# A change to a kernel

A Trainium2 kernel in raw Bass. Each change is traced through the code before it is run; then its result is given, and at the end why.

## The inputs

From the reference program:

~~~python
D_MODEL = 1024
BATCH = 1
SEQ = 256
DEPTH = 1
RET_HEADS = 4
RET_DK = 256
RET_DV = 512
RET_CHUNK = 128
RET_QK_W = RET_HEADS * RET_DK
RET_V_W = RET_HEADS * RET_DV
ATT_GROUPS = ((128, 1), (512, 4), (2048, 16))
N_ATT_GROUPS = len(ATT_GROUPS)
ATT_HEADS_PER_GROUP = 4
ATT_HEAD_DIM = 128
ATT_GROUP_W = ATT_HEADS_PER_GROUP * ATT_HEAD_DIM
N_ATT_HEADS = N_ATT_GROUPS * ATT_HEADS_PER_GROUP
REL_BUCKETS = 32
REL_MAX_DIST = 2048
D_FF = 4 * D_MODEL
N_BRANCHES = 2
RMS_EPS = 1e-6
GN_EPS = 1e-5
ROPE_BASE = 10000.0
IN_SIZES = ([RET_QK_W, RET_QK_W, RET_V_W, RET_V_W]
            + [ATT_GROUP_W] * (3 * N_ATT_GROUPS)
            + [D_MODEL] * N_BRANCHES)
IN_COLS = sum(IN_SIZES)
IN_OFFSETS = [sum(IN_SIZES[:i + 1]) for i in range(len(IN_SIZES) - 1)]
DEPTH_2 = 2
MLA_HEADS = 8
MLA_NOPE = 64
MLA_ROPE = 32
MLA_V = 64
MLA_Q_RANK = 256
MLA_KV_RANK = 128
Q_BLOCK = 128
POS_MAX_OFFSET = 4096
MLSTM_HEADS = 4
MLSTM_DH = 64
MLSTM_CHUNK = 64
M_INIT = -1e30
TOP_K = 2
def setup_inputs(seed=0):
    out = dict(first_inputs(seed))
    for name, value in second_inputs(seed + 1).items():
        if name != "x":
            out[name + "_2"] = value
    return out
def setup_inputs(seed=0):
    import zlib
    import numpy as np
    out = dict(_drawn_inputs(seed))
    spreads = {}
    factors = {'norm1_g': 3.435,
     'ret_gn_g': 5.767,
     'ret_gn_b': 5.675,
     'norm2_g': 2.747,
     'mla_q_norm_2': 8.0,
     'mla_kv_norm_2': 8.0,
     'mlstm_norm_2': 8.0,
     'ssd_conv_b_2': 8.0,
     'ssd_d_2': 8.0,
     'ssd_norm_2': 6.902,
     'router_group_b_2': 8.0,
     'router_expert_b_2': 7.161}
    for name, (base, spread) in spreads.items():
        noise = np.random.default_rng([zlib.crc32(name.encode()), seed]).standard_normal(out[name].shape)
        drawn = base * np.exp(spread * noise) if base else spread * noise
        out[name] = __import__('jax').numpy.asarray(drawn.astype(out[name].dtype))
    for name, factor in factors.items():
        out[name] = (out[name] * factor).astype(out[name].dtype)
    return out
~~~

## The kernel

This version passes the check below. Parts that the changes do not touch are left out, as marked.

~~~python
from contextlib import ExitStack
import concourse.bass as bass
import numpy as np
from concourse import mybir
F32 = mybir.dt.float32
F32R = mybir.dt.float32r
I32 = mybir.dt.int32
ALU = mybir.AluOpType
ACT = mybir.ActivationFunctionType
AX = mybir.AxisListType
P = 128
S = 256
TOK = S // P
D = 1024
KC = D // P
NT = 512
# ... lines 17 to 20 left out
BUCKETS, MAX_DIST = 32, 2048
FF_TILES = 4096 // NT
LAYERS = 2
MH, NOPE, ROPE, MV = 8, 64, 32, 64
QD = NOPE + ROPE
LH, LDH = 4, 64
SH, SP_, SG, SN = 4, 64, 2, 128
CONV = 5
XBC = SH * SP_ + 2 * SG * SN
XBC_CH = XBC // P
# ... lines 31 to 33 left out
ROW_B, ROW_LO = 32, 64
NEG = -1e30
UNIT = 1024
SLOTS = 4
RAW = 8
PIECE = 2
UP = 4
# ... lines 41 to 59 left out
L_UQ = L_UKV + 1
L_REST = L_UQ + 2
N_POS2 = 3 * UP
L_OUT = L_REST + N_POS2
# ... lines 64 to 78 left out
T_LAYERS = T_MLP + 2 * FF_TILES
LT_X = 0
LT_MLA = LT_X + 4
LT_OUT = LT_MLA + 2
LT_X2 = LT_OUT + 8
LT_MOE = LT_X2 + 4
LT = LT_MOE + 2 * EXPERTS
# ... lines 86 to 105 left out
IN2 = {"cq": 0, "ckv": 256, "kr": 384, "mg": 416, "dt": 432, "xbc": 512, "z": 1280,
# ... lines 107 to 121 left out
def program(nc, A):
    ctx = ExitStack()
    with ctx:
# ... lines 125 to 128 left out
        def sem(name):
            return ctx.enter_context(nc.semaphore(name))
# ... lines 131 to 141 left out
        arena = sb("arena", [P, 20480])
        scr = sb("scr", [P, 2, 384])
        sm = sb("sm", [P, 896])
        pos_i = sb("pos_i", [P, TOK], I32)
        G = pb("G", [P, 2, NT])
        AC = pb("AC", [P, 4, NT])
        T = pb("T", [P, 2, NT])
        AC_tok = AC[:, :, :].rearrange("p (t c) n -> p t (c n)", t=TOK)
        raw_landed = [sem("raw_landed%d" % s) for s in range(RAW // PIECE)]
# ... lines 151 to 166 left out
        unit_used = sem("unit_used")
# ... lines 168 to 208 left out
        g_free = sem("g_free")
# ... lines 210 to 215 left out
        sx_T = sem("sx_T")
        sx_out = sem("sx_out")
        rows_T = sem("rows_T")
        rows_out = sem("rows_out")
        mmax_ready = sem("mmax_ready")
        meT_ready = sem("meT_ready")
# ... lines 222 to 256 left out
        q_ready = sem("q_ready")
        ms_ready = sem("ms_ready")
        meT_out = sem("meT_out")
        mo_out = sem("mo_out")
        mo_ready = sem("mo_ready")
        lrow_ready = sem("lrow_ready")
# ... lines 263 to 268 stand in the diff
        lnum_out = sem("lnum_out")
        lmul_ready = sem("lmul_ready")
        lqk_ready = sem("lqk_ready")
        lstm_ready = sem("lstm_ready")
        x2_ready = sem("x2_ready")
        logits_out = sem("logits_out")
# ... lines 275 to 301 left out
        P2 = arena[:, 0:5120].rearrange("p (t n) -> p t n", t=TOK)
        HB = arena[:, 5120:7168].rearrange("p (t n) -> p t n", t=TOK)
        WK = 7168
# ... lines 305 to 309 left out
        scan = [arena[:, a:a + 4 * P] for a in (17664, 19488)]
# ... lines 311 to 313 left out
        row2 = {n: mod[:, a:b] for n, (a, b) in ROW2.items()}
        V2 = mod[:, ROWS2 + 8:ROWS2 + 8 + 1024].rearrange("p (t n) -> p t n", t=TOK)
        cvw = sm[:, 400:436]
        cv_w, cv_b = cvw[:, 0:30].rearrange("p (c k) -> p c k", k=CONV), cvw[:, 30:36]
# ... lines 318 to 321 left out
        Q = arena[:, WK:WK + 1536].rearrange("p (t n) -> p t n", t=TOK)
        KF = arena[:, WK + 1536:WK + 3072].rearrange("p (t n) -> p t n", t=TOK)
        mqT = arena[:, WK + 3096:WK + 5144].rearrange("p (h s) -> p h s", s=S)
        mkT = arena[:, WK + 5144:WK + 7192].rearrange("p (h s) -> p h s", s=S)
        me = arena[:, WK + 7192:WK + 8216].rearrange("p (b t s) -> p b t s", b=2, t=TOK)
        meT = arena[:, WK + 8216:WK + 9240].rearrange("p (b n) -> p b n", b=2)
        mmax, mnm, mden, mrden = sm[:, 64:80], sm[:, 80:96], sm[:, 96:112], sm[:, 112:128]
        lw = arena[:, WK + 3096:WK + 5144].rearrange("p (j t s) -> p j t s", j=4, t=TOK)
        lqkT = [HB[:, c // 2, 512 + c % 2 * S:512 + (c % 2 + 1) * S] for c in range(4)]
        lnum = arena[:, WK + 7192:WK + 8232].rearrange("p (h t d n) -> p h t d n", h=LH, t=TOK, d=2)
        cen = arena[:, WK + 8240:WK + 8752]
        csq = arena[:, WK + 8752:WK + 9264]
        lfloor, lden = [sm[:, a:a + 16].rearrange("p (h t d) -> p h t d", h=LH, t=TOK) for a in (160, 176)]
        xpad = arena[:, WK:WK + 1560].rearrange("p (c s) -> p c s", c=XBC_CH)
        xc = arena[:, WK + 1560:WK + 3096].rearrange("p (c s) -> p c s", c=XBC_CH)
        XT = arena[:, WK:WK + 512].rearrange("p (t n) -> p t n", t=TOK)
# ... lines 338 to 345 stand in the diff
        bst = sm[:, 208:304].rearrange("p (k n) -> p k n", n=6)
        mv = sm[:, 304:336].rearrange("p (k n) -> p k n", n=2)
        comb = sm[:, 336:368]
        lsum = sm[:, 72:80]
        wt4 = sm[:, 496:500]
# ... lines 351 to 372 left out
        def done(n):
            return n + SLOTS
        @block.sync
        def _(sp):
            def piece(at, s):
                src = A["w_stream"][at] if isinstance(at, int) else A["w_stream"][bass.ds(at, 1), :, :].rearrange("o p n -> p (o n)")
                sp.dma_start(w_raw[:, s * PIECE:(s + 1) * PIECE, :].rearrange("p u n -> p (u n)"), src).then_inc(raw_landed[s], 16)
# ... lines 380 to 388 left out
            for (_, kind, k), (at, _, _) in zip(rounds, rounds[1:]):
# ... lines 390 to 398 left out
                if at == 2:
# ... lines 400 to 402 left out
            with sp.Fori(ADA_BEFORE[-1] + 1, UNITS // RAW) as i:
                for s in range(n_ring):
                    sp.wait_ge(lo_ready, i * RAW + PIECE * (s + 1) - RAW)
# ... lines 406 to 411 left out
        def _(pool):
            pool.memset(mod[:, 2 * D:], 0.0).then_inc(mod_cleared_b, 1)
            def lo(n, k, width):
                pool.wait_ge(hi_ready, n + (k + 1))
                for a in range(0, UNIT, width):
# ... lines 417 to 423 stand in the diff
            with pool.Fori(0, U_LAYERS // RAW) as i:
                lo_round(i * RAW, UNIT // 2)
            ahead = L_OUT + SLOTS
            with pool.Fori(0, LAYERS) as l:
# ... lines 428 to 440 stand in the diff
                    lo_round(i * RAW + n, UNIT // 2)
        @block.scalar
        def _(act):
            def hi(n, k):
                if isinstance(n, int):
                    landed = (ring_round((n + k) // RAW) + 1) * 16
                else:
                    landed = n * (16 // RAW) + (k // RAW + N_ADA + 1) * 16
                act.wait_ge(raw_landed[k % RAW // PIECE], landed)
                act.wait_ge(unit_used, n + k + 1)
                act.activation(w_hi[:, k % SLOTS, :], w_raw[:, k % RAW, :], ACT.Copy).then_inc(hi_ready, 1)
            def his(a, b, n=0):
                for k in range(a, b):
                    hi(n, k)
            def turn_hi(n, dst, c0, nch, free=None):
                for t in range(TOK):
                    act.wait_ge(t_ready, n + t + 1)
                    if free is not None and t == 0:
                        act.wait_ge(unit_used, free)
                    act.activation(dst[:, c0:c0 + nch, t * P:(t + 1) * P],
                                   T[:, t, 0:nch * P].rearrange("p (c n) -> p c n", n=P), ACT.Copy).then_inc(t_hi, 1)
# ... lines 462 to 472 left out
            def turn_hi_x(n, t):
                for b in range(2):
                    act.wait_ge(t_ready, n + b + 1)
                    act.activation(xT_hi[:, 4 * b:4 * b + 4, t * P:(t + 1) * P],
                                   T[:, b, :].rearrange("p (c n) -> p c n", n=P), ACT.Copy).then_inc(t_hi, 1)
            def activate(kind, n_done):
                act.wait_ge(unit_used, n_done)
# ... lines 480 to 483 left out
            def ffn_step(kind, e, last, n, k, t, ndown):
# ... lines 485 to 487 left out
                ahead = ndown + UP if e < last - 1 else 2 * ndown
# ... lines 489 to 494 left out
            def mod_rows(i):
                act.wait_ge(mod_sum, i + 1)
                v = ADA_ORDER[i]
                act.activation(mod[:, v * D:(v + 1) * D].rearrange("p (b n) -> p b n", b=2), G[:, :, :], ACT.Copy).then_inc(mod_out, 1)
# ... lines 499 to 504 left out
            for h in range(N_AH):
                act.wait_ge(bias_row, h + 1)
                act.activation(bias_vec[:, h, :], row_banks[h % len(row_banks)], ACT.Copy).then_inc(bias_rows_out, 1)
# ... lines 508 to 525 left out
            for j in range(N_RET_IN + 1):
                his(U_RET_IN + UP * (j + 1), U_RET_IN + UP * (j + 2))
                if 1 <= j <= 4:
                    for tk in range(TOK):
                        act.wait_ge(rqk_ready, 2 * (j - 1) + tk + 1)
                        act.activation(qkT[:, 4 * (j - 1):4 * j, tk * P:(tk + 1) * P],
                                       T[:, tk, :].rearrange("p (c n) -> p c n", n=P), ACT.Copy).then_inc(rqk_out, 1)
                if 6 <= j < 6 + RH:
                    h = j - 6
                    act.wait_ge(ro_ready, h + 1)
                    act.activation(tile(h), AC[:, 2:4, :], ACT.Copy).then_inc(ro_out, 1)
                    root(R_GN + h, sm[:, 32 + 2 * h:34 + 2 * h])
                if 8 <= j < N_RET_IN:
                    act.wait_ge(unit_used, done(U_RET_IN + UP * (j + 1)))
# ... lines 540 to 546 left out
            def load_bias(q):
# ... lines 548 to 551 left out
                for t, (c0, n) in enumerate(((0, P), (P, S))):
                    a = S - 1 - t * P
                    src = flat[:, a:a + P * (2 * S - 1)].rearrange("h (p n) -> p h n", n=2 * S - 1)[:, :, 0:n]
                    act.dma_start(rel[g][:, :, c0:c0 + n], src).then_inc(rel_loaded[g], 16)
# ... lines 556 to 558 left out
            for p in range(-UP, N_POS):
                if p < N_POS - 1:
                    his(POS0 + p + SLOTS, POS0 + p + SLOTS + 1)
                if turn_at(p):
# ... lines 563 to 565 left out
                    act.activation(aqkT[g % 2][:, 4 * qk:4 * qk + 4, tk * P:(tk + 1) * P],
                                   T[:, n % 2, :].rearrange("p (c n) -> p c n", n=P), ACT.Copy).then_inc(aqk_out, 1)
# ... lines 568 to 578 left out
                if k is not None:
                    g, h = k // AH, k % AH
                    act.wait_ge(ao_ready, k + 1)
                    act.activation(tile(3 * g)[:, :, h * ADH:(h + 1) * ADH],
                                   AC[:, 3, 0:256].rearrange("p (t n) -> p t n", t=TOK), ACT.Copy).then_inc(ao_out, 1)
# ... lines 584 to 587 left out
                if j >= 0 and p % UP == UP - 1:
                    act.wait_ge(unit_used, done(U_GATE + UP * (j + 1)))
# ... lines 590 to 601 left out
            act.dma_start(row2["ln2_g"], A["norm_f_g"].partition_broadcast(P)).then_inc(normf_loaded, 16)
# ... lines 603 to 616 left out
            with act.Fori(0, LAYERS) as l:
# ... lines 618 to 629 left out
                act.wait_ge(g_free, l * LM + (G_CREDIT + M_LAYERS + 1))
# ... lines 631 to 638 left out
                act.activation(ea, row2["a_log"], ACT.Exp).then_inc(sp_exp, 1)
                his(L_UKV, L_REST, n)
                turn_hi(t + LT_MLA, yT_hi, 0, 3)
                his(L_REST, L_REST + 2, n)
                for tk in range(TOK):
                    act.wait_ge(unit_used, done(n + L_UQ))
                    kv = (G if tk == 0 else T)[:, :, :].rearrange("p c (h d) -> p (c h) d", d=NOPE + MV)
                    act.activation(KF[:, tk, :].rearrange("p (h d) -> p h d", d=QD)[:, :, 0:NOPE], kv[:, :, 0:NOPE], ACT.Copy)
                    act.activation(V2[:, tk, :].rearrange("p (h d) -> p h d", d=MV), kv[:, :, NOPE:], ACT.Copy).then_inc(kv_out, 1)
                his(L_REST + 2, L_REST + SLOTS, n)
                def turned(m):
                    qk, tk, hg = m // 4, m // 2 % 2, m % 2
                    act.wait_ge(mqkT_ready, l * 8 + m + 1)
                    act.activation((mqT, mkT)[qk][0:QD, 4 * hg:4 * hg + 4, tk * P:(tk + 1) * P],
                                   T[0:QD, m % 2, :].rearrange("p (c n) -> p c n", n=P), ACT.Copy).then_inc(mqkT_out, 1)
                def to_xpad(m):
                    act.wait_ge(sx_T, l * 3 + m + 1)
                    if m < 2:
                        dst, src = xpad[:, 0:4, 2 + m * P:2 + (m + 1) * P], T[:, m, :].rearrange("p (c n) -> p c n", n=P)
# ... lines 658 to 663 stand in the diff
                        his(ahead, ahead + 1, n)
                    if p in (1, 2):
                        turned(2 * p - 2)
                        turned(2 * p - 1)
                    if p == 3:
                        for m in range(4, 8):
                            turned(m)
                    if p == 4:
                        to_xpad(0)
                        to_xpad(1)
                    if p == 5:
                        to_xpad(2)
                        act.wait_ge(rows_T, l + 1)
                        act.activation(mrow, T[:, 1, 0:S], ACT.Copy).then_inc(rows_out, 1)
# ... lines 678 to 683 stand in the diff
                        if h >= 2:
                            act.wait_ge(meT_ready, l * MH + h - 1)
                        for tk in range(TOK):
# ... lines 687 to 698 stand in the diff
                for c in range(XBC_CH):
                    act.activation(xc[:, c, :], xc[:, c, :], ACT.Silu, bias=cv_b[:, c:c + 1])
                act.activation(P2[:, :, IN2["z"]:IN2["z"] + 256], P2[:, :, IN2["z"]:IN2["z"] + 256], ACT.Silu).then_inc(conv_act, 1)
                def lstm_weights(h):
                    for j in (2 * h, 2 * h + 1):
                        d = j % 2
                        act.wait_ge(lrow_ready, l * 8 + j + 1)
                        if h >= 2 and d == 0:
                            act.wait_ge(lnum_ready, l * LH + h - 1)
                        for st, a, b in spans(d):
                            i = act.activation(lw[:, j % 4, st, a:b], AC[:, d, st * S + a:st * S + b], ACT.Exp,
                                               bias=rows_p[:, st, ROW_B * d + h:ROW_B * d + h + 1])
                        i.then_inc(lexp_ready, 1)
                lstm_weights(0)
                act.wait_ge(sxt_T, l + 1)
                act.activation(XT, T[:, 0, :].rearrange("p (t n) -> p t n", t=TOK), ACT.Copy).then_inc(sxt_out, 1)
# ... lines 715 to 721 stand in the diff
                for h in range(LH):
                    if h >= 1:
                        lstm_weights(h)
                    for j in (2 * h, 2 * h + 1):
                        d = j % 2
                        c = d * SH + h
                        act.wait_ge(srow_ready, l * 8 + j + 1)
                        if h >= 2 and d == 0:
                            act.wait_ge(sy_ready, l * SH + h - 1)
                        for st, a, b in spans(d):
                            i = act.activation(sw[:, j % 4, st, a:b], (AC[:, 2, :], T[:, 1, :])[d][:, st * S + a:st * S + b], ACT.Exp,
                                               bias=ncs[:, st * 8 + c:st * 8 + c + 1])
                        i.then_inc(sexp_ready, 1)
                    if h == 0:
                        act.wait_ge(lfl_in, l + 1)
# ... lines 737 to 742 stand in the diff
                        act.wait_ge(g_free, l * LM + (G_CREDIT + M_LAYERS + N_IN2))
                        act.activation(P2[:, :, IN2["mo"]:IN2["mo"] + 256], P2[:, :, IN2["mo"]:IN2["mo"] + 256], ACT.Sigmoid).then_inc(lgate, 1)
                    if q == 1:
                        root(r + 2, sm[:, 64:72])
                        root(r + 3, sm[:, 72:76])
                    if q == 4:
                        root(r + 4, var[0])
                down_his(n, L_OUT, t + LT_OUT, 4, gate_and_roots)
# ... lines 751 to 754 left out
                his(L_MOE + 3, L_MOE + 6, n)
# ... lines 756 to 771 left out
        def _(pe):
# ... lines 773 to 776 left out
            def up_unit(n, k, u, banks):
# ... lines 778 to 784 left out
                i.then_inc(unit_used, 1)
# ... lines 786 to 788 left out
            def up_tile(n, k, u, t, banks, amid=None):
# ... lines 790 to 798 left out
                if t == TOK - 1:
                    i.then_inc(unit_used, 1)
# ... lines 801 to 807 left out
            def up_normed(n, k, banks, tn, src, ready, at):
                pe.wait_ge(ready, at + 1)
                turn_x(tn, 0, src)
                pe.wait_ge(t_lo, tn + 2)
                for u in range(UP):
                    if u == UP - 1:
                        pe.wait_ge(ready, at + 2)
# ... lines 815 to 819 left out
            def down(n, k, nch, first, last, c0=0):
                def step(c, t):
# ... lines 822 to 826 left out
                    if t == TOK - 1:
                        i.then_inc(unit_used, 1)
# ... lines 829 to 910 left out
            for j in range(N_RET_IN):
                if j == 0:
                    up_normed(0, U_RET_IN, G, T_H1, h_sb, h_ready, 0)
                else:
                    if j < 10:
                        pe.wait_ge(g_free, G_CREDIT + j - 1)
# ... lines 917 to 932 left out
            def ret_head(q):
                pe.wait_ge(y_ready, q // 2 + 1)
                if q >= 2 * RH - (N_ADA - 2):
                    pe.wait_ge(g_free, G_CREDIT + M_ATT_IN + 1)
# ... lines 937 to 941 left out
            def att_qk_turn(g, n, n_turned, n_eT):
                tk, qk = n // 2, n % 2
                pe.wait_ge(g_free, G_CREDIT + M_ATT_IN + 3 * g + 2)
# ... lines 945 to 967 left out
            def att_values(k):
                b, v = k % 2, tile(3 * (k // AH) + 2)[:, :, k % AH * ADH:(k % AH + 1) * ADH]
                pe.wait_ge(g_free, G_CREDIT + M_ATT_IN + 3 * (k // AH) + 3)
# ... lines 971 to 977 left out
            for p in range(-UP, N_POS):
                j = p // UP + 3
                if p % UP == 0 and p >= 0:
                    if j < N_ATT_IN + 2:
                        pe.wait_ge(g_free, G_CREDIT + M_ATT_IN + j - 1)
# ... lines 983 to 1010 left out
            with pe.Fori(0, LAYERS) as l:
                n = l * L_UNITS + U_LAYERS
                tb = l * LT + T_LAYERS
# ... lines 1014 to 1020 left out
                pe.wait_ge(t_lo, tb + (LT_MLA + TOK))
                pe.wait_ge(g_free, m + 1)
# ... lines 1023 to 1029 left out
                i.then_inc(unit_used, 1)
                pe.wait_ge(g_free, m + 2)
                for c in range(2):
# ... lines 1033 to 1038 left out
                    i.then_inc(unit_used, 1)
# ... lines 1040 to 1059 left out
                def conv_turn(k):
                    if k == 0:
                        pe.wait_ge(mqkT_out, l * 8 + 8)
                        pe.wait_ge(g_free, m + 3)
                    if k == 2:
                        pe.wait_ge(sx_out, l * 3 + 1)
# ... lines 1066 to 1070 left out
                def mla_scores(h):
                    if h >= 1:
                        pe.wait_ge(me_ready, l * MH + h)
# ... lines 1074 to 1076 left out
                def mla_turn(h):
                    pe.wait_ge(me_ready, l * MH + (h + 1))
                    if h >= 2:
                        pe.wait_ge(meT_out, l * MH + (h - 1))
# ... lines 1081 to 1084 left out
                    i.then_inc(meT_ready, 1)
                def mla_values(h):
                    pe.wait_ge(meT_out, l * MH + (h + 1))
                    if h >= 1:
                        pe.wait_ge(mo_out, l * MH + h)
# ... lines 1090 to 1094 left out
                    i.then_inc(mo_ready, 1)
                def mlstm_rows(h):
                    for j in (2 * h, 2 * h + 1):
                        if j >= 2:
                            pe.wait_ge(lexp_ready, l * 8 + (j - 1))
                        row(AC[:, j % 2, :], j % 2 * LH + h, (mask_f, mask_b)[j % 2]).then_inc(lrow_ready, 1)
# ... lines 1101 to 1263 left out
        def _(dve):
            dep = dve.drain
            def lo(n, dst_hi, dst_lo, c0, nch):
                for t in range(TOK):
                    dve.wait_ge(t_hi, n + t + 1)
                    s = slice(t * P, (t + 1) * P)
                    dve.tensor_tensor(dst_lo[:, c0:c0 + nch, s], T[:, t, 0:nch * P].rearrange("p (c n) -> p c n", n=P),
                                      dst_hi[:, c0:c0 + nch, s].bitcast(F32), ALU.subtract).then_inc(t_lo, 1)
# ... lines 1272 to 1277 left out
            def down_los(n, q0, q1):
                for q in range(q0, q1):
                    lo(n + 2 * q, yT_hi, yT_lo, 2 * (q % 2), 2)
# ... lines 1281 to 1375 left out
            def decayed(h):
# ... lines 1377 to 1379 left out
                dve.tensor_tensor(scr[:, h % 2, :], T[:, h % 2, 0:384], decay[:, h, :], ALU.mult).then_inc(rs_out, 1)
# ... lines 1381 to 1437 left out
            dve.wait_ge(unit_used, done(U_RET_OUT + 4 * RH))
# ... lines 1439 to 1441 left out
            for p in range(-UP, N_POS):
                k = head_at(p, 3)
                if k is not None:
# ... lines 1445 to 1447 left out
                    dve.tensor_copy(a_eT[k % 2], T[:, k % 2, 0:384]).then_inc(aeT_out, 1)
# ... lines 1449 to 1470 left out
            dve.tensor_tensor(adiff.rearrange("p (g n) -> p g n", g=3), amx.rearrange("p (g n) -> p g n", g=3),
                              aM.unsqueeze(1).to_broadcast([P, 3, 8]), ALU.subtract).then_inc(lse_diff, 1)
# ... lines 1473 to 1496 left out
            def acc_wait(n, n_done, t):
                if t == 0:
                    dve.wait_ge(acc_ready, n)
                else:
                    dve.wait_ge(unit_used, n_done)
# ... lines 1502 to 1504 left out
            for t in range(TOK):
                acc_wait(ACC_ATT, done(U_WO), t)
# ... lines 1507 to 1523 left out
            for t in range(TOK):
                acc_wait(ACC_WO, done(U_MLP), t)
# ... lines 1526 to 1571 left out
            def normed(n, t, g, b, out_sem):
                dve.scalar_tensor_tensor(x_sb[:, t, :], x_sb[:, t, :], mv[:, t, 0:1], row2[g], ALU.subtract, ALU.mult)
                inverse_root(n, t)
                dve.scalar_tensor_tensor(x_sb[:, t, :], x_sb[:, t, :], var[t], row2[b], ALU.mult, ALU.add).then_inc(out_sem, 1)
# ... lines 1576 to 1584 left out
            for t in range(TOK):
                acc_wait(ACC_MLP, done(U_LAYERS), t)
# ... lines 1587 to 1626 left out
            with dve.Fori(0, LAYERS) as l:
                n = l * L_UNITS + U_LAYERS
                tb = l * LT + T_LAYERS
# ... lines 1630 to 1636 left out
                def in_tile(j):
                    k = L_IN + (j + 1) * UP if j < 2 else L_REST + (j - 1) * UP
                    read_tile(P2[:, :, j * NT:(j + 1) * NT], (G, AC, G, AC, G)[j], n + done(k))
# ... lines 1640 to 1660 left out
                dve.wait_ge(unit_used, n + done(L_REST))
# ... lines 1662 to 1668 left out
                rope(qh[:, :, :, NOPE:NOPE + hr], qh[:, :, :, NOPE + hr:QD], t1, t2,
                     *[v.unsqueeze(2).to_broadcast([P, TOK, MH, hr]) for v in (cosM, sinM)]).then_inc(q_ready, 1)
# ... lines 1671 to 1676 left out
                dve.tensor_copy(KF.rearrange("p t (h d) -> p t h d", d=QD)[:, :, :, NOPE:QD],
                                kr.unsqueeze(2).to_broadcast([P, TOK, MH, ROPE])).then_inc(kv_ready, 1)
# ... lines 1679 to 1705 left out
                for d in range(2):
                    dve.tensor_tensor(rows_p[:, :, ROW_B * d:ROW_B * d + 4], GT[:, :, 8 * d:8 * d + 4], cs[:, :, 4 * d:4 * d + 4], ALU.subtract)
                dve.tensor_scalar(ncs.rearrange("p (t c) -> p t c", t=TOK), cs[:, :, 8:16], -1.0, None, ALU.mult)
                dve.tensor_copy(rows_p[:, :, 4:12], cs[:, :, 8:16]).then_inc(rows_w, 1)
                in_tile(2)
                def mla_max(h):
                    dve.wait_ge(ms_ready, l * MH + (h + 1))
# ... lines 1713 to 1723 stand in the diff
                    dve.wait_ge(mo_ready, l * MH + (h + 1))
# ... lines 1725 to 1774 stand in the diff
                    dve.tensor_tensor(xdt[:, :, d, :].rearrange("p t (h n) -> p t h n", h=SH), xh,
                                      SP[:, :, 8 + 4 * d:12 + 4 * d].unsqueeze(3).to_broadcast([P, TOK, SH, SP_]), ALU.mult)
                dve.wait_ge(mcol_ready, l + 1)
                col = G[:, 0, 0:TOK * P].rearrange("p (t n) -> p t n", t=TOK)
                for d in range(2):
                    i = dve.tensor_tensor(lfloor[:, :, :, d], col[:, :, ROW_B * d:ROW_B * d + 4].rearrange("p t h -> p h t"),
                                          cs[:, :, 4 * d:4 * d + 4].rearrange("p t h -> p h t"), ALU.add)
                i.then_inc(lfl_in, 1)
                for h in range(LH):
                    dve.wait_ge(lqk_ready, l * LH + (h + 1))
                    for j in (2 * h, 2 * h + 1):
                        dve.wait_ge(lexp_ready, l * 8 + (j + 1))
                        for st, a, b in spans(j % 2):
# ... lines 1788 to 1820 stand in the diff
                dve.tensor_tensor(cen2, cen2, wide(row2["mlstm_norm"]), ALU.mult)
                dep()
# ... lines 1823 to 1841 stand in the diff
                for t in range(TOK):
                    acc_wait(l * LACC + (ACC_LAYERS + 1), n + done(L_ROUTER), t)
                    residual_stats(t, (lambda: lo_x(tb + LT_X2, 0)) if t == 1 else None)
                    if t == 0:
                        dve.wait_ge(ln_rows_loaded, l * 16 + 16)
                    normed(r + 4 + t, t, "ln1_g", "ln1_b", x2_ready)
                lo_x(tb + (LT_X2 + 2), 1)
                dve.wait_ge(unit_used, n + done(L_MOE))
                dve.tensor_copy(logitsT, AC[0:EGROUPS + EXPERTS, 0, 0:S]).then_inc(logits_out, 1)
                dve.wait_ge(logits_ready, l + 1)
                dve.tensor_tensor(rlog, AC[:, 1, 0:TOK * 32].rearrange("p (t n) -> p t n", t=TOK)[:, :, 0:EGROUPS + EXPERTS], wide(row2["router_b"]), ALU.add).then_inc(g_free, 1)
                dep()
                first_max(rlog[:, :, 0:4], r_m[:, :, 0:1], r_g)
                dve.tensor_tensor(rt_e[:, :, 0:4], rlog[:, :, 0:4], r_m[:, :, 0:1].to_broadcast([P, TOK, 4]), ALU.subtract)
                dve.tensor_tensor(r_pr, rlog[:, :, 4:20].rearrange("p t (g e) -> p t g e", g=EGROUPS),
                                  r_g.unsqueeze(3).to_broadcast([P, TOK, EGROUPS, EPG]), ALU.mult)
# ... lines 1858 to 1897 left out
                for t in range(TOK):
                    acc_wait(l * LACC + (ACC_LAYERS + 2), n + done(L_UNITS), t)
# ... lines 1900 to 1920 left out
def weight_stream(a):
# ... lines 1922 to 1926 left out
    for l in range(LAYERS):
        w = a["w_in_2"][l]
        at, sizes = {}, (("cq", 256), ("ckv", 128), ("kr", 32), ("mq", 256), ("mk", 256), ("mv", 256), ("mo", 256),
# ... lines 1930 to 1951 left out
def bucket_of(dist):
    exact = BUCKETS // 2
    d = np.maximum(dist, 1).astype(np.float32)
    scale = np.float32(np.log(MAX_DIST / exact))
# ... lines 1956 to 1981 left out
    for at in (0, ROW_LO):
# ... lines 1983 to 1991 left out
def kernel(**inputs):
# ... lines 1993 to 2001 left out
    for name, src in (("norm1_g", "norm1_g"), ("norm2_g", "norm2_g"), ("norm_f_g", "norm_f_g"), ("gn_g", "ret_gn_g"), ("gn_b", "ret_gn_b")):
# ... lines 2003 to 2014 left out
    A = {n: nc.dram_tensor(n, v.shape, mybir.dt.from_np(v.dtype), kind="ExternalInput").ap() for n, v in arrays.items()}
    A["rel_scratch"] = nc.dram_tensor("rel_scratch", (N_AH, P + 1, NT), F32, kind="Internal").ap()
    A["out"] = nc.dram_tensor("out", a["x"].shape, F32, kind="ExternalOutput").ap()
# ... lines 2018 to 2020 left out
~~~

## The check

Each version is built for the chip and then run in the instruction-level simulator with its race detector on. The run must end, and the outputs must be finite and agree with the reference within bounds. A version can fail by a data race, a semaphore race, a deadlock, NaN or inf, wrong values, a read of memory that it has not written, or a refusal by the build. The simulator fills memory that was never written with NaN and refuses most reads of bytes that still belong to an earlier tile.

## Change 1, to the kernel above

~~~diff
--- before.py
+++ after.py
@@ -263,6 +263,8 @@
         q_out = sem("q_out")
         rows_w = sem("rows_w")
         scan_done = sem("scan_done")
+        pad_ready = sem("pad_ready")
+        tap_out = sem("tap_out")
         row_hi = sem("row_hi")
         row_ready = sem("row_ready")
         mcol_ready = sem("mcol_ready")
@@ -338,8 +340,7 @@
         xdt = arena[:, WK + 512:WK + 1536].rearrange("p (t d n) -> p t d n", t=TOK, d=2)
         cbs = [scr[:, :, :].rearrange("p b n -> p (b n)")[:, 0:512], arena[:, WK + 1560:WK + 2072]]
         sw = arena[:, WK + 5144:WK + 7192].rearrange("p (j t s) -> p j t s", j=4, t=TOK)
-        ys = arena[:, WK + 5144:WK + 5656].rearrange("p (t n) -> p t n", t=TOK)
-        ysq = arena[:, WK + 5656:WK + 6168].rearrange("p (t n) -> p t n", t=TOK)
+        ys, ysq = [P2[:, :, IN2[k]:IN2[k] + 256] for k in ("mq", "mk")]
         ffn_a = arena[:, WK:WK + 512].rearrange("p (t n) -> p t n", t=TOK)
         logitsT = arena[0:EGROUPS + EXPERTS, WK + 1024:WK + 1024 + S]
         moe_h = arena[:, WK + 512:WK + 1024].rearrange("p (t n) -> p t n", t=TOK)
@@ -417,7 +418,11 @@
                     cols = slice(a, a + width)
                     i = pool.tensor_tensor(w_lo[:, k % SLOTS, cols], w_raw[:, k % RAW, cols],
                                            w_hi[:, k % SLOTS, cols].bitcast(F32), ALU.subtract)
+                    if width < UNIT // 2 and a + width < UNIT:
+                        pool.drain()
                 i.then_inc(lo_ready, 1)
+                if width < UNIT // 2:
+                    pool.drain()
             def lo_round(n, width):
                 for s in range(RAW):
                     lo(n, s, width)
@@ -428,13 +433,15 @@
                 n = l * L_UNITS + U_LAYERS
                 with pool.Fori(0, ahead // RAW) as i:
                     lo_round(i * RAW + n, UNIT // 4)
-                for k in range(ahead // RAW * RAW, ahead):
+                for k in range(ahead // RAW * RAW, ahead - 1):
                     lo(n, k, UNIT // 4)
                 for j in range(2 * SH):
                     pool.wait_ge(sexp_ready, l * 8 + (j + 1))
                     for st, a, b in spans(j % 2):
                         i = pool.tensor_tensor(sw[:, j % 4, st, a:b], sw[:, j % 4, st, a:b], cbs[j // 4][:, st * S + a:st * S + b], ALU.mult)
                     i.then_inc(sw_ready, 1)
+                    if j == 3:
+                        lo(n, ahead - 1, UNIT // 4)
                 for k in range(ahead, (ahead // RAW + 1) * RAW):
                     lo(n, k, UNIT // 4)
                 with pool.Fori(ahead // RAW + 1, L_UNITS // RAW) as i:
@@ -658,6 +665,11 @@
                     else:
                         dst, src = xpad[:, 4:6, 2:2 + S], T[:, 0, :].rearrange("p (c n) -> p c n", n=S)
                     act.activation(dst, src, ACT.Copy).then_inc(sx_out, 1)
+                def mla_eT(h):
+                    act.wait_ge(meT_ready, l * MH + (h + 1))
+                    if h >= 2:
+                        act.wait_ge(mo_ready, l * MH + (h - 1))
+                    act.activation(meT[:, h % 2, :], T[:, h % 2, :], ACT.Copy).then_inc(meT_out, 1)
                 for p in range(N_POS2 + 1):
                     if p >= 1 and p != N_POS2 - 1:
                         ahead = L_REST + SLOTS + min(p - 1, N_POS2 - 2)
@@ -678,6 +690,15 @@
                         act.activation(masks_r, masks, ACT.Copy)
                         act.activation(sel_r, sel, ACT.Copy)
                         act.activation(ident_r, ident[:, :], ACT.Copy)
+                    if p == 6:
+                        act.wait_ge(pad_ready, l + 1)
+                        act.wait_ge(sx_out, l * 3 + 3)
+                        for c in range(XBC_CH):
+                            i = act.activation(xc[:, c, :], xpad[:, c, 0:S], ACT.Copy, scale=cv_w[:, c, 0:1])
+                        i.then_inc(tap_out, 1)
+                    if p == 8:
+                        act.wait_ge(unit_used, n + done(L_REST + 2 * UP))
+                        act.activation(P2[:, :, 3 * NT:4 * NT], AC[:, 0:2, :], ACT.Copy).then_inc(g_free, 1)
                     h = p - 5
                     if 0 <= h < MH:
                         act.wait_ge(mmax_ready, l * MH + h + 1)
@@ -687,12 +708,15 @@
                             i = act.activation(me[:, h % 2, tk, :], AC[:, 2, tk * S:(tk + 1) * S], ACT.Exp, scale=QD ** -0.5,
                                                bias=mnm[:, 2 * h + tk:2 * h + tk + 1], accum_out=mden[:, 2 * h + tk:2 * h + tk + 1])
                         i.then_inc(me_ready, 1)
+                    if 0 <= p - 6:
+                        mla_eT(p - 6)
                     if p == 9:
                         for tk in range(TOK):
                             act.wait_ge(lqk_T, l * TOK + tk + 1)
                             for c in range(4):
                                 i = act.activation(lqkT[c][:, tk * P:(tk + 1) * P], AC[:, tk, c * P:(c + 1) * P], ACT.Copy)
                             i.then_inc(lqk_out, 1)
+                mla_eT(MH - 1)
                 act.wait_ge(scan_done, l + 1)
                 act.activation(rowT[0:ROW_LO], mrow[0:ROW_LO], ACT.Copy).then_inc(row_hi, 1)
                 act.wait_ge(conv_done, l + 1)
@@ -715,7 +739,6 @@
                 for g in range(SG):
                     act.wait_ge(scb_ready, l * SG + g + 1)
                     act.activation(cbs[g], T[:, 1 - g, :], ACT.Copy).then_inc(scb_out, 1)
-                his(L_OUT + SLOTS - 1, L_OUT + SLOTS, n)
                 def lstm_out(h):
                     act.wait_ge(lnum_ready, l * LH + h + 1)
                     act.activation(lnum[:, h, :, :, :], G[:, 0, 0:4 * (LDH + 1)].rearrange("p (t d n) -> p t d n", t=TOK, d=2), ACT.Copy).then_inc(lnum_out, 1)
@@ -737,6 +760,8 @@
                         act.activation(lfloor, lfloor, ACT.Exp, scale=-1.0).then_inc(lfl_out, 1)
                     if h >= 1:
                         lstm_out(h - 1)
+                    if h == 1:
+                        his(L_OUT + SLOTS - 1, L_OUT + SLOTS, n)
                 lstm_out(LH - 1)
                 def gate_and_roots(q):
                     if q == 0:
@@ -1713,11 +1738,6 @@
                     dve.tensor_reduce(mmax[:, 2 * h:2 * h + 2], AC[:, 2, :].rearrange("p (t n) -> p t n", t=TOK), AX.X, ALU.max)
                     dep()
                     dve.tensor_scalar(mnm[:, 2 * h:2 * h + 2], mmax[:, 2 * h:2 * h + 2], -QD ** -0.5, None, ALU.mult).then_inc(mmax_ready, 1)
-                def mla_eT(h):
-                    dve.wait_ge(meT_ready, l * MH + (h + 1))
-                    if h >= 2:
-                        dve.wait_ge(mo_ready, l * MH + (h - 1))
-                    dve.tensor_copy(meT[:, h % 2, :], T[:, h % 2, :]).then_inc(meT_out, 1)
                 def mla_out(h):
                     dve.reciprocal(mrden[:, 2 * h:2 * h + 2], mden[:, 2 * h:2 * h + 2])
                     dep()
@@ -1725,50 +1745,46 @@
                     dve.tensor_tensor(HB[:, :, h * MV:(h + 1) * MV], AC[:, 3, 0:2 * MV].rearrange("p (t n) -> p t n", t=TOK),
                                       mrden[:, 2 * h:2 * h + 2].unsqueeze(2).to_broadcast([P, TOK, MV]), ALU.mult).then_inc(mo_out, 1)
                 def conv_tap(k):
-                    if k == 0:
-                        dve.wait_ge(sx_out, l * 3 + 3)
+                    if k == 1:
+                        dve.wait_ge(tap_out, l + 1)
                     for c in range(XBC_CH):
-                        src = xpad[:, c, k:k + S]
-                        if k == 0:
-                            i = dve.tensor_scalar(xc[:, c, :], src, cv_w[:, c, 0:1], None, ALU.mult)
-                        else:
-                            i = dve.scalar_tensor_tensor(xc[:, c, :], src, cv_w[:, c, k:k + 1], xc[:, c, :], ALU.mult, ALU.add)
+                        i = dve.scalar_tensor_tensor(xc[:, c, :], xpad[:, c, k:k + S], cv_w[:, c, k:k + 1], xc[:, c, :], ALU.mult, ALU.add)
                     return i
-                def running_max():
-                    dve.wait_ge(rows_out, l + 1)
-                    for q, k in enumerate((1, 2, 4, 8, 16, 32, 64, 128)):
-                        src, dst = scan[q % 2], scan[(q + 1) % 2]
-                        for at, shift in ((0, -k), (ROW_B, k)):
-                            i = dve.tensor_tensor(dst[at:at + 4, P:P + S], src[at:at + 4, P:P + S], src[at:at + 4, P + shift:P + shift + S], ALU.max)
-                        if k == 128:
-                            i.then_inc(scan_done, 1)
-                        dep()
+                def running_max(q):
+                    src, dst = scan[q % 2], scan[(q + 1) % 2]
+                    for at, shift in ((0, -(2 ** q)), (ROW_B, 2 ** q)):
+                        i = dve.tensor_tensor(dst[at:at + 4, P:P + S], src[at:at + 4, P:P + S], src[at:at + 4, P + shift:P + shift + S], ALU.max)
+                    if q == 7:
+                        i.then_inc(scan_done, 1)
+                    dep()
+                scan_at = {6: (0, 1), 7: (2,), 8: (3,), 11: (4, 5), 12: (6, 7)}
+                def row_low():
                     dve.wait_ge(row_hi, l + 1)
                     dve.tensor_tensor(rowT[ROW_LO:P], mrow[0:ROW_LO], rowT[0:ROW_LO].bitcast(F32), ALU.subtract).then_inc(row_ready, 1)
                 for p in range(4, N_POS2 + 4):
                     if p == 4:
                         dve.wait_ge(mqkT_out, l * 8 + 8)
                         dve.memset(xpad[:, :, 0:2], 0.0)
-                        dve.memset(xpad[:, :, S + 2:S + 4], 0.0)
+                        dve.memset(xpad[:, :, S + 2:S + 4], 0.0).then_inc(pad_ready, 1)
                     if 8 <= p < 8 + MH:
                         mla_out(p - 8)
                     if 4 <= p < 4 + MH:
                         mla_max(p - 4)
-                    if 6 <= p < 6 + MH:
-                        mla_eT(p - 6)
-                    if p == 7:
-                        in_tile(3)
                     if p == N_POS2 + 1:
                         dve.wait_ge(unit_used, n + done(L_REST + 3 * UP))
                         dve.tensor_copy(vaug[:, :, :, 0:LDH], G[:, :, 0:LH * LDH].rearrange("p t (h n) -> p t h n", h=LH))
                         dve.tensor_copy(P2[:, :, IN2["mo"]:IN2["mo"] + 256], G[:, :, LH * LDH:]).then_inc(g_free, 1)
-                    if 6 <= p < 6 + CONV:
+                    if 7 <= p < 6 + CONV:
                         i = conv_tap(p - 6)
                         if p == 5 + CONV:
                             i.then_inc(conv_done, 1)
                         dep()
-                    if p == 6 + CONV:
-                        running_max()
+                    if p == 6:
+                        dve.wait_ge(rows_out, l + 1)
+                    for q in scan_at.get(p, ()):
+                        running_max(q)
+                    if p == N_POS2 + 2:
+                        row_low()
                 xh = XT.rearrange("p t (h n) -> p t h n", h=SH)
                 dve.wait_ge(sxt_out, l + 1)
                 for d in range(2):
@@ -1788,33 +1804,43 @@
                             i = dve.scalar_tensor_tensor(lw[:, j % 4, st, a:b], (AC[:, 3, :], T[:, 0, :])[h % 2][:, st * S + a:st * S + b],
                                                          LDH ** -0.5, lw[:, j % 4, st, a:b], ALU.mult, ALU.mult)
                     i.then_inc(lmul_ready, 1)
-                down_los(tb + LT_OUT, 0, 2)
-                dve.wait_ge(lnum_out, l * LH + LH)
+                ysh = ys.rearrange("p t (h n) -> p t h n", h=SH)
+                dve.tensor_tensor(ysh, xh, row2["d_skip"].unsqueeze(1).unsqueeze(3).to_broadcast([P, TOK, SH, SP_]), ALU.mult)
+                lsum_th, cen_th, csq_th = [v.rearrange("p (t h n) -> p t h n", t=TOK, h=LH) for v in (lsum, cen, csq)]
+                var_th = sm[:, 64:72].rearrange("p (t h n) -> p t h n", t=TOK, h=LH)
+                def centred(h0, h1):
+                    dve.wait_ge(lnum_out, l * LH + h1)
+                    hs = slice(h0, h1)
+                    below, den = lnum[:, hs, :, :, LDH], lden[:, hs]
+                    dve.scalar_tensor_tensor(den, below, -1.0, below, ALU.mult, ALU.max)
+                    dep()
+                    dve.tensor_tensor(den, den, lfloor[:, hs], ALU.max)
+                    dep()
+                    dve.reciprocal(den, den)
+                    dep()
+                    heads_d = [lnum[:, hs, :, d, 0:LDH] for d in range(2)]
+                    for d in range(2):
+                        dve.tensor_tensor(heads_d[d], heads_d[d], den[:, :, :, d].unsqueeze(3).to_broadcast([P, h1 - h0, TOK, LDH]), ALU.mult)
+                    dep()
+                    c, q, s = cen_th[:, :, hs, :], csq_th[:, :, hs, :], lsum_th[:, :, hs, :]
+                    dve.tensor_tensor(c.rearrange("p t h n -> p h t n"), heads_d[0], heads_d[1], ALU.add)
+                    dep()
+                    dve.tensor_reduce(s, c, AX.X, ALU.add)
+                    dep()
+                    dve.tensor_scalar(s, s, -1.0 / LDH, None, ALU.mult)
+                    dep()
+                    dve.tensor_tensor(c, c, s.to_broadcast([P, TOK, h1 - h0, LDH]), ALU.add)
+                    dep()
+                    dve.tensor_tensor(q, c, c, ALU.mult)
+                    dep()
+                    dve.tensor_reduce(var_th[:, :, hs, :], q, AX.X, ALU.add)
                 dve.wait_ge(lfl_out, l + 1)
-                below = lnum[:, :, :, :, LDH]
-                dve.scalar_tensor_tensor(lden, below, -1.0, below, ALU.mult, ALU.max)
-                dep()
-                dve.tensor_tensor(lden, lden, lfloor, ALU.max)
-                dep()
-                dve.reciprocal(lden, lden)
-                dep()
-                heads_d = [lnum[:, :, :, d, 0:LDH].rearrange("p h t n -> p t h n") for d in range(2)]
-                for d in range(2):
-                    dve.tensor_tensor(heads_d[d], heads_d[d], lden[:, :, :, d].rearrange("p h t -> p t h").unsqueeze(3).to_broadcast([P, TOK, LH, LDH]), ALU.mult)
-                dep()
-                cen8, csq8 = [v.rearrange("p (k n) -> p k n", n=LDH) for v in (cen, csq)]
-                dve.tensor_tensor(cen8.rearrange("p (t h) n -> p t h n", t=TOK), heads_d[0], heads_d[1], ALU.add)
-                dep()
-                dve.tensor_reduce(lsum, cen8, AX.X, ALU.add)
-                dep()
-                dve.tensor_scalar(lsum, lsum, -1.0 / LDH, None, ALU.mult)
-                dep()
-                dve.tensor_tensor(cen8, cen8, lsum.unsqueeze(2).to_broadcast([P, 8, LDH]), ALU.add)
-                dep()
-                dve.tensor_tensor(csq, cen, cen, ALU.mult)
-                dep()
-                dve.tensor_reduce(sm[:, 64:72], csq8, AX.X, ALU.add)
+                centred(0, 2)
+                down_los(tb + LT_OUT, 0, 1)
+                centred(2, LH)
+                down_los(tb + LT_OUT, 1, 2)
                 rstd(r + 2, sm[:, 64:72], 1.0 / LDH, 1e-5)
+                cen8 = cen.rearrange("p (k n) -> p k n", n=LDH)
                 dve.tensor_tensor(cen8, cen8, sm[:, 64:72].unsqueeze(2).to_broadcast([P, 8, LDH]), ALU.mult)
                 dep()
                 cen2 = cen.rearrange("p (t n) -> p t n", t=TOK)
@@ -1823,19 +1849,17 @@
                 dve.wait_ge(lgate, l + 1)
                 dve.tensor_tensor(HB[:, :, 512:768], cen2, P2[:, :, IN2["mo"]:IN2["mo"] + 256], ALU.mult).then_inc(lstm_ready, 1)
                 dve.wait_ge(sy_ready, l * SH + SH)
-                ysh = ys.rearrange("p t (h n) -> p t h n", h=SH)
-                dve.tensor_tensor(ysh, xh, row2["d_skip"].unsqueeze(1).unsqueeze(3).to_broadcast([P, TOK, SH, SP_]), ALU.mult)
-                dep()
                 dve.tensor_tensor(ys, ys, G[:, 1, :].rearrange("p (t n) -> p t n", t=TOK), ALU.add)
                 dep()
                 dve.tensor_tensor(ys, ys, P2[:, :, IN2["z"]:IN2["z"] + 256], ALU.mult)
                 dep()
                 dve.tensor_tensor(ysq, ys, ys, ALU.mult)
                 dep()
-                dve.tensor_reduce(sm[:, 72:76], ysq.rearrange("p t (g n) -> p (t g) n", g=SG), AX.X, ALU.add)
+                ss_tg = sm[:, 72:76].rearrange("p (t g n) -> p t g n", t=TOK, g=SG)
+                dve.tensor_reduce(ss_tg, ysq.rearrange("p t (g n) -> p t g n", g=SG), AX.X, ALU.add)
                 rstd(r + 3, sm[:, 72:76], 1.0 / P, 1e-6)
-                ysg = ys.rearrange("p t (g n) -> p (t g) n", g=SG)
-                dve.tensor_tensor(ysg, ysg, sm[:, 72:76].unsqueeze(2).to_broadcast([P, 4, P]), ALU.mult)
+                ysg = ys.rearrange("p t (g n) -> p t g n", g=SG)
+                dve.tensor_tensor(ysg, ysg, ss_tg.to_broadcast([P, TOK, SG, P]), ALU.mult)
                 dep()
                 dve.tensor_tensor(HB[:, :, 768:1024], ys, wide(row2["ssd_norm"]), ALU.mult).then_inc(heads_ready, 1)
                 down_los(tb + LT_OUT, 2, 4)
~~~

### Trace

1. Hunks in order.
 - Semaphores `pad_ready` and `tap_out` are added.
 - `ys`, `ysq` move from arena WK+5144.. to the P2 columns of "mq" and "mk".
 - Pool: drains in `lo` at width 256; unit `ahead - 1` moves behind sw product j=3.
 - ACT gains `mla_eT`, conv tap 0, and the copy of AC[:, 0:2] into P2[:, :, 1536:2048] with a `g_free` increment. `his(L_OUT + SLOTS - 1, ...)` moves to h == 1.
 - DVE loses `mla_eT`, `in_tile(3)` and tap 0. The running max is spread over p = 6, 7, 8, 11, 12, with `row_low` at p = 14.
 - DVE: the mLSTM normalisation is split into `centred(0, 2)` and `centred(2, LH)`; the d_skip product moves earlier; the ss reduction is 4-D.

2. `ys` in P2. Tile 3 is columns 1536:2048. z ends at 1536, and tile 4 in G is split into 256 columns for `vaug` and 256 for "mo", so tile 3 holds mq and mk. The PE turn of mq, mk gives `lqk_T`; ACT waits for it at p = 9, before its exps for the mLSTM. DVE writes `ysh` after waiting `lexp_ready` l*8+8, so after that turn. Sigmoid and Silu touch the disjoint mo and z columns. Next layer, ACT rewrites the columns at p = 8, long after DVE's `heads_ready` and the layer's later DVE results. The old place was inside `sw`, which Pool and PE still use, so the early d_skip write needs the new place. Closed by `dve.wait_ge(lexp_ready, l * 8 + (j + 1))`.

3. Pool `lo`. With UP = 4, L_REST = L_UKV + 3 and L_OUT = L_REST + 12. Tiles 0 and 1 take 8 units, so with L_UKV = 8 (its line is left out) L_OUT = 23 and `ahead` = 27. The Fori does 0..23, the list 24, 25, then 26 after j = 3, then 27..31. Each unit occurs once. The drains only add order inside Pool.

4. Does Pool's unit 26 deadlock? It waits `hi_ready`, given by ACT at h == 1 after the sexp of j = 2, 3 and `lstm_out(0)`. Pool passes j = 3 on exactly those sexp increments. `lstm_out(0)` needs PE's lnum 0, which needs DVE's `lmul_ready`, not Pool's lo. The ACT wait is unit_used n+27, meaning unit 22, the last of the tile-4 projection, used; DVE reads that tile at p = 13, before the heads. Unit 26 serves only the down projection that follows the heads. No cycle.

5. `mla_eT` on ACT. Loop p = 6..12 gives h = 0..6, and the trailing call gives h = 7: eight copies. First trip, p = 6: exp(1), then wait meT_ready 1. Could turn(0) need something ACT does later? exp(2) at p = 7 already waits meT_ready 1 (`h - 1` with h = 2), so turn(h) never depends on exp(h+2). Middle trip, h = 3, p = 9: waits mo_ready 2, values of head 1. Those need meT_out 2 (given at p = 7) and mo_out 1, from DVE p = 8; exp(4), just issued, needed mmax 5 from DVE p = 8 after that mla_out. Last trip, h = 7: mo_ready 6 needs mo_out 5 at DVE p = 12, where DVE waits only for mo_ready 5 and its own scans. Closed.

6. Memory of `mla_eT`. T[h%2] is overwritten by turn(h+2) only after `meT_out` h+1, and meT[h%2] waits for values(h-2). DVE's next `mla_out` still waits `mo_ready`. The deleted DVE wait was no one else's only cover: `cen` and `csq` overlap meT but are written after `lnum_out`, behind all values.

7. Tile 3 on ACT. At p = 8, `his` has just handled unit L_REST+11, which needs unit_used L_REST+12; the copy waits done(L_REST+8) = L_REST+12. It is the same value, so it adds no stall. Shapes are both [128, 2, 512], and ACT may read PSUM.

8. `g_free` now has two incrementers. Can ACT's fourth credit satisfy PE's wait for m+3? PE takes m+3 in `conv_turn(0)`, before sx_T 1, and ACT waits for that at p = 4. So the third credit precedes ACT's. Can DVE's tile-4 credit overtake? At p = 13 DVE has passed `mla_out(4)`, whose mo_ready 5 comes from exp(4) at ACT p = 9, after the copy at p = 8. The increments are ordered by that chain, and the fourth is the one that frees AC 0, 1. Other PE waits on this count are partly left out.

9. Conv tap 0. ACT at p = 6 waits `pad_ready` and sx_out 3; the latter covers its own writes of xpad. DVE's memsets at p = 4 come before `mla_max(0)`, so no cycle. xc covers WK+1560..3096, over KF, whose turns finished by mqkT_out 8; mqT begins at WK+3096 exactly. The scale is a [P, 1] SBUF operand, legal on ScalarE by the Trainium skill's ScalarE page. Who guarantees cv_w is loaded for ACT? The old DVE tap had only the sx_out wait after the memset, so the load wait lay either earlier on DVE, covered by `pad_ready`, or on the ACT side; the exact line is left out.

10. Taps 1..4 run at p = 7..10. Tap 1 waits `tap_out`, and every tap ends in `dep()`. `conv_done` at p = 10 still gates the Silu and XT, which reuses xpad.

11. Running max. q = 0, 1 at p = 6, 2 at 7, 3 at 8, 4, 5 at 11, 6, 7 at 12: shifts 1..128 once each, in order, ending in scan[0] as before. DVE at p = 6 waits rows_out, given by ACT at p = 5. Each step drains. The two scan buffers, 17664..18176 and 19488..20000, miss xc, me, meT and lnum (which end by 16408). The Trainium skill's VectorE page measures stale same-engine reads after writes on VectorE when no semaphore stands between them; `dep()`, an explicit drain, serves here. Other users of those addresses are in lines left out.

12. `row_low` at p = 14 waits `row_hi`, which ACT gives after `mla_eT(7)` and `scan_done` (p = 12). `mla_eT(7)` needs no more than mo_out 5, as in step 5, or 6 if PE does values(6) first, given at p = 13 + 1 at the latest before `row_low`. `mla_out(7)` at p = 15 is not needed. Closed.

13. `centred(0, 2)`: lnum_out 2 covers heads 0, 1; ACT meanwhile writes heads 2, 3, disjoint blocks of 260 floats. den is [128, 2, 2, 2], broadcast to [128, 2, 2, 64], matching heads_d in h, t, n order. `c.rearrange("p t h n -> p h t n")` matches. s is [128, 2, 2, 1], filled by an X reduction and broadcast on its unit dim. Var columns are t*4+h, the same k order that `cen8` uses. `lfl_out` is waited first. Every dependent pair has `dep()`.

14. `down_los(0, 1)` between the halves waits t_hi that ACT gives after `lstm_out(3)`, so `centred(2, 4)` finds its lnum_out ready. `root(r + 2)` still follows both los as before. `lsum` at 72:80 is dead when ss takes 72:76. The ss views are t, g in the old (t g) order; 4-D is needed because P2's token step is not 2*128, and it is used throughout. `ysh` reads d_skip earlier; its load wait is left out, though a_log and other row2 rows are used much earlier.

15. Nothing traced fails. The riskiest new access is ACT's copy into P2 with the shared `g_free` count; `act.wait_ge(sx_T, l * 3 + m + 1)` orders it behind the third credit and the mo_ready chain puts it before the fifth. What remains is in unseen lines on loads and addresses. The forecast is a pass.

Verdict before the run: it passes the check (chance of passing: 77 in 100).

### Result

The version passed the check. It also gave the right result on a Trainium2 chip.

## Why change 1 passed

A near version failed with a data race:

~~~text
RaceCondition: Single-core race (core 0)
READ(arena) without proper synchronization with prior op WRITE(arena) which is Activation instruction #420, but this READ is only synchronized with Activation instructions through #418.
Prior Instruction I-1628 : ACT Activation wait:S[sx_T]>=R[Activation_tmp_1625] out=[dt.float32@arena_set+8210:[[20480, 128], [260, 2], [1, 256]]] in=[dt.float32@T_set:[[1024, 128], [1, 512]], 0, 1, 0] func=ActivationFunctionType.Copy  update:S[sx_out]++1
[cut]
~~~

From that version to this one:

~~~diff
--- before.py
+++ after.py
@@ -693,4 +693,5 @@
                     if p == 6:
                         act.wait_ge(pad_ready, l + 1)
+                        act.wait_ge(sx_out, l * 3 + 3)
                         for c in range(XBC_CH):
                             i = act.activation(xc[:, c, :], xpad[:, c, 0:S], ACT.Copy, scale=cv_w[:, c, 0:1])
~~~

The easiest place to break is tap 0, now on ScalarE, which reads what the same engine has just written. `to_xpad(2)` at p = 5 writes `xpad[:, 4:6, 2:2 + S]`; at p = 6 `xpad[:, c, 0:S]` is read. Being later in the queue does not order the two. `act.wait_ge(sx_out, l * 3 + 3)` does: each `to_xpad` adds one on completion, so the third increment proves all three copies landed. `pad_ready` covers only VectorE's memsets.

The near version lacked that wait. Its message names the write: 8210 is WK + 4 * 260 + 2, a [2, 256] block of 260-wide rows, exactly channels 4 and 5, with `update:S[sx_out]++1`. The reader is cut off; it is likely ACT's tap 0 at c = 4, since the added wait stands directly before that loop. The deciding rule comes from the message: the read was ordered only through #418, the write was #420. The VectorE page of the Trainium skill supports it by measuring a ScalarE accumulator output read stale as the next op's `scale`.

In the kernel before the change, tap 0 ran on VectorE behind `dve.wait_ge(sx_out, l * 3 + 3)`. Onward, `tap_out` is incremented by the last tap copy and awaited before tap 1. The near version was not run on a chip as far as is shown.

The trace in hindsight. The forecast was right. Step 9 decided it: it read the `sx_out` wait as cover for ACT's own xpad writes, which is what the near version lacked. Step 12 is loose, though not false, in "given at p = 13 + 1 at the latest": mo_out 6 comes from `mla_out(5)` at p = 13; p = 14 gives mo_out 7. The closing stands, since both precede `row_low`. Step 15 ranked the P2 copy and `g_free` as riskiest, while the near fault lay in tap 0. Steps 3, 8, 9, 11 and 14 leaned on left-out lines: L_UKV, other `g_free` waits, the cv_w and d_skip loads, other users of the scan addresses. The pass shows no fault there in the simulator, and the chip result was right.

To carry over. When an operation moves onto the engine that produced its input, check that a wait covering the last producing write, or an explicit drain, stands between the two, since ScalarE queue order alone was not accepted here as ordering a read after a write.
